# A change to a kernel

A Trainium2 kernel in raw Bass. Each change is traced through the code before it is run; then its result is given, and at the end why.

## The inputs

From the reference program:

~~~python
D_MODEL = 1024
BATCH = 1
SEQ = 128
DEPTH = 1
DEC_BATCH = 1
DEC_SEQ = 512
PAST_LEN = 128
GRID_W = 64
N_FOURIER_GROUPS = 4
FOURIER_GROUP_DIM = 128
D_FOURIER = N_FOURIER_GROUPS * FOURIER_GROUP_DIM
RWKV_HEAD_DIM = 64
D_RWKV = D_MODEL
N_RWKV_HEADS = D_RWKV // RWKV_HEAD_DIM
LORA_W = 64
LORA_A = 64
LORA_G = 128
N_DIR = 2
SHORT_CONV = 3
GN_EPS = 64e-5
N_EXPERTS = 16
CAPACITY_FACTOR = 2
D_EXPERT = 2048
LN_EPS = 1e-5
DEEPNORM_ALPHA = (2.0 * DEPTH) ** 0.25
DEEPNORM_BETA = (8.0 * DEPTH) ** -0.25
IN_WIDTHS = (D_FOURIER, 3 * D_RWKV, N_DIR * LORA_W, N_DIR * LORA_A, LORA_G, D_MODEL, D_MODEL)
D_IN = sum(IN_WIDTHS)
SPLIT_POINTS = tuple(sum(IN_WIDTHS[:i + 1]) for i in range(len(IN_WIDTHS) - 1))
kernel_name = "fnet_rwkv7_ec_moe_diffusion_step"
_drawn_inputs = setup_inputs
def setup_inputs(seed: int = 0) -> dict:
    key = jax.random.key(seed)
    ks = iter(jax.random.split(key, 40))
    nrm = lambda shape, s: jax.random.normal(next(ks), shape, jnp.float32) * s
    D, R, H, N, E, L = D_MODEL, D_RWKV, N_RWKV_HEADS, RWKV_HEAD_DIM, N_EXPERTS, DEPTH
    conv_center = jnp.zeros((SHORT_CONV, 1), jnp.float32).at[SHORT_CONV // 2].set(1.0)
    return {
        "x_prompt": nrm((BATCH, SEQ, D), 1.0),
        "x_sample": nrm((DEC_BATCH, DEC_SEQ, D), 1.0),
        "state_fwd": nrm((DEC_BATCH, L, H, N, N), 0.5),
        "state_bwd": nrm((DEC_BATCH, L, H, N, N), 0.5),
        "c": nrm((DEC_BATCH, D), 1.0),
        "c_ctx": nrm((D,), 1.0),
        "w_ada": nrm((L, D, 6 * D), 0.5 * D ** -0.5),
        "b_ada": nrm((L, 6 * D), 0.02),
        "w_in": nrm((L, D, D_IN), D ** -0.5),
        "conv_w": conv_center + nrm((L, SHORT_CONV, 3 * R), 0.2),
        "w_decay0": jax.random.uniform(next(ks), (L, N_DIR, R), jnp.float32, -6.0, -1.0),
        "w_decay_up": nrm((L, N_DIR, LORA_W, R), 0.1 * LORA_W ** -0.5),
        "a0": nrm((L, N_DIR, R), 0.1),
        "a_up": nrm((L, N_DIR, LORA_A, R), 0.1 * LORA_A ** -0.5),
        "g_up": nrm((L, LORA_G, R), LORA_G ** -0.5),
        "k_k": 0.85 + nrm((L, R), 0.05),
        "k_a": 1.0 + nrm((L, R), 0.05),
        "r_k": nrm((L, H, N), 0.1),
        "gn_g": 1.0 + nrm((L, R), 0.05),
        "gn_b": nrm((L, R), 0.02),
        "w_fo": nrm((L, D_FOURIER, D), D_FOURIER ** -0.5),
        "w_ro": nrm((L, R, D), R ** -0.5),
        "w_out": nrm((L, D, D), DEEPNORM_BETA * D ** -0.5),
        "ln1_g": 1.0 + nrm((L, D), 0.05),
        "ln1_b": nrm((L, D), 0.02),
        "w_router": nrm((L, D, E), D ** -0.5),
        "w_e1": nrm((L, E, D, D_EXPERT), D ** -0.5),
        "w_e3": nrm((L, E, D, D_EXPERT), D ** -0.5),
        "w_e2": nrm((L, E, D_EXPERT, D), DEEPNORM_BETA * D_EXPERT ** -0.5),
        "ln2_g": 1.0 + nrm((L, D), 0.05),
        "ln2_b": nrm((L, D), 0.02),
    }
def setup_inputs(seed=0):
    import zlib
    import numpy as np
    out = dict(_drawn_inputs(seed))
    spreads = {}
    factors = {'state_fwd': 8.0,
     'state_bwd': 8.0,
     'w_decay_up': 7.616,
     'gn_g': 27.6,
     'gn_b': 64.0,
     'ln1_b': 2.833,
     'ln2_b': 2.772}
    for name, (base, spread) in spreads.items():
        noise = np.random.default_rng([zlib.crc32(name.encode()), seed]).standard_normal(out[name].shape)
        drawn = base * np.exp(spread * noise) if base else spread * noise
        out[name] = __import__('jax').numpy.asarray(drawn.astype(out[name].dtype))
    for name, factor in factors.items():
        out[name] = (out[name] * factor).astype(out[name].dtype)
    return out
~~~

## The kernel

This version passes the check below. Parts that the changes do not touch are left out, as marked.

~~~python
from contextlib import ExitStack
import numpy as np
import concourse.bass as bass
from concourse import mybir
F32, F32R, BF16 = mybir.dt.float32, mybir.dt.float32r, mybir.dt.bfloat16
ALU = mybir.AluOpType
ACT = mybir.ActivationFunctionType
P = 128
DM = 1024
KD = DM // P
LAT, CTX = 512, 128
TOK = LAT + CTX
NT = TOK // P
CT = NT - 1
HD = 64
FG = 4
D_IN = 6016
COL_RKV, COL_LORA, COL_GATE = 512, 3584, 3968
NE = 16
DE = 2048
CAP_L, CAP_C = 2 * LAT // NE, 2 * CTX // NE
CAP = CAP_L + CAP_C
FQ = 4
FW = DE // FQ
LEVELS = 7
# ... lines 26 to 31 left out
def shape_constants():
# ... lines 33 to 53 left out
    c["dft_lat"] = np.stack([cl, -sl]).astype(np.float32)
    cx, sx = dft(CTX)
    c["dft_ctx"] = np.concatenate([cx, -sx], 1).astype(np.float32)
    c["iota_slot"] = np.tile(np.arange(1, CAP + 1, dtype=np.float32), (P, 1))
# ... lines 58 to 108 stand in the diff
            sp.dma_start(dch[:, :], d["dft_ch"]).then_inc(s_dft, 16)
# ... lines 110 to 221 stand in the diff
                for t in range(NT):
                    last = pe.matmul(wide[t // 4][:, (t % 4) * 2 * P:(t % 4 + 1) * 2 * P], uT[:, g, t * P:(t + 1) * P],
                                     dch[:, :], start=True, stop=True)
                last.then_inc(s_z, 1)
# ... lines 226 to 232 left out
                                  start=(t + m == 0), stop=(t == CT - 1 and m == 1))
                for m in range(2):
                    last = pe.matmul(out[:, LAT:TOK], z[:, g % 2, CT, m * P:(m + 1) * P], dctx[:, m * P:(m + 1) * P],
                                     start=(m == 0), stop=(m == 1))
# ... lines 237 to 252 stand in the diff
                    act.wait_ge(s_f, g - 1)
                act.activation(z[:, g % 2, 0:CT, :], wide[0][:, :].rearrange("p (t n) -> p t n", t=CT), ACT.Copy)
                act.activation(z[:, g % 2, CT, :], wide[1][:, 0:2 * P], ACT.Copy)
                act.drain().then_inc(s_zs, 1)
def scan_phase(nc, d, ident, hT, lora, spare):
    NG, NPROB = NT, 4
    ORDER = [0, 3, 1, 2, 4]
    PAIRS = ((0, 3), (1, 2), (4,))
    SLOT = {0: 0, 3: 1, 1: 0, 2: 1, 4: 0}
    POS = {g: n for n, g in enumerate(ORDER)}
    rounds = [(gs, l) for gs in PAIRS for l in range(1, LEVELS)]
# ... lines 264 to 275 left out
    parts = [(n // 3, "XUS"[n % 3]) for n in range(3 * CT - 1)]
    latent = lambda dr, n: n if dr == 0 else CT - 1 - n
    with ExitStack() as ctx:
        sb = lambda n, s, dt=F32: ctx.enter_context(nc.sbuf_tensor(n, s, dt))
        sem = lambda n: ctx.enter_context(nc.semaphore(n))
# ... lines 281 to 291 left out
        AR = [[sb(f"AR{m}{n}", [P, NT, 2, P]) for n in range(2)] for m in range(2)]
        K = [sb(f"K{n}", [P, TOK]) for n in range(2)]
        B = [sb(f"B{n}", [P, TOK]) for n in range(2)]
# ... lines 295 to 299 left out
        TT, M = [spare[:, n * NG * NPROB * P:(n + 1) * NG * NPROB * P].rearrange("p (g q n) -> p g q n", g=NG, q=NPROB)
# ... lines 301 to 307 left out
        F = [ctx.enter_context(nc.psum_tensor(f"ps_scan{n}", [P, 1024], F32)) for n in range(4)]
# ... lines 309 to 315 left out
        wide = ((0, LAT), (LAT, TOK))
        s_const, s_masks, s_parps, s_clear = sem("s_scan_const"), sem("s_masks"), sem("s_par_ps"), sem("s_states_clear")
        s_wr, s_wup, s_wg, s_stin = [sem("s_w_rkv0"), sem("s_w_rkv1")], sem("s_w_up"), sem("s_w_g"), sem("s_state_in")
        s_turn, s_kk = sem("s_turn"), sem("s_kk")
        s_cur, s_job, s_free = sem("s_par_cur"), sem("s_front_mm"), sem("s_front_read")
        s_mid, s_sig, s_sq, s_rt = sem("s_conv_mid"), sem("s_sigmoids"), sem("s_k_squared"), sem("s_norm_root")
# ... lines 322 to 328 left out
        s_sp, s_x, s_xs, s_u, s_us, s_sn, s_s = (sem("s_state_scaled"), sem("s_x_mm"), sem("s_x_sb"), sem("s_u_mm"),
# ... lines 330 to 335 left out
        block = ctx.enter_context(nc.Block())
        rows = [("conv_w", 0, 0, 72), ("w_decay0", 1, 0, 16), ("a0", 1, 16, 16), ("k_k", 1, 32, 8), ("k_a", 1, 40, 8),
# ... lines 338 to 351 left out
        def _(sp):
            for name, tile, r0, n in rows:
                a = d[name]
                if name == "r_k":
                    src = a[0].rearrange("(j h) n -> j (h n)", h=2)
# ... lines 357 to 431 left out
            def body(i, m, first, last):
                def tt_start(n):
                    g = ORDER[n]
                    g_.wait_ge(s_am, (i * NG + n + 1) * NPROB)
                    g_.tensor_tensor(TT[:, g, :, :], TT[:, g, :, :], ident[:, :].unsqueeze(1).broadcast_to([P, NPROB, P]), ALU.add).then_inc(s_tt0, 1)
                def m_off(n):
                    g, l = steps[n]
                    g_.wait_ge(s_ms, i * NG + POS[g] + 1)
                    if slot_before[n] is not None:
                        g_.wait_ge(s_z, i * NS + slot_before[n] + 1)
                    for h in range(2):
                        ins = g_.tensor_tensor(Mo[:, SLOT[g], h::2, :], M[:, g, h::2, :], levels[:, :, l, :], ALU.mult)
                    ins.then_inc(s_mo, 1)
                for n in range(NG - 1):
                    tt_start(n)
                m_off(0)
                m_off(1)
                tt_start(NG - 1)
                for n in range(2, NS):
                    m_off(n)
# ... lines 452 to 745 left out
        def _(v):
# ... lines 747 to 886 left out
            def state(i, m, n):
                for dr in range(2):
# ... lines 889 to 891 left out
                    for h in range(2):
                        hs = slice(h * HD, (h + 1) * HD)
                        src, e = b_chain(dr)[hs, 2 * P + h * HD:2 * P + (h + 1) * HD], eT[m][hs, dr, 0, c:c + 1]
                        if c == CT:
                            ins = v.tensor_scalar(Sctx[dr][hs, hs], src, e, None, ALU.mult)
# ... lines 897 to 903 left out
            def body(i, m, first, last):
# ... lines 905 to 941 left out
def merge_phase(nc, d, ident, hT, x1, h2, affT, posT):
    G1, SH2, SC2 = 2 * DM, 3 * DM, 4 * DM
    with ExitStack() as ctx:
        sb = lambda n, s: ctx.enter_context(nc.sbuf_tensor(n, s, F32))
        sem = lambda n: ctx.enter_context(nc.semaphore(n))
        fT, ygT = sb("fourierT", [P, FG, TOK]), sb("ygT", [P, KD, TOK])
# ... lines 948 to 962 left out
        F = [ctx.enter_context(nc.psum_tensor(f"ps_merge{n}", [P, 1024], F32)) for n in range(4)]
        s_w, s_wo, s_vec, s_x = [sem("s_w_merge0"), sem("s_w_merge1")], sem("s_w_out"), sem("s_vec"), sem("s_x_again")
        s_mm, s_gate, s_mt = sem("s_merge_mm"), sem("s_gate_sb"), sem("s_mergedT")
        s_o, s_osb, s_st, s_sd, s_x1 = sem("s_out_mm"), sem("s_mix_added"), sem("s_ln1_var"), sem("s_ln1_std"), sem("s_x1")
# ... lines 967 to 970 left out
        block = ctx.enter_context(nc.Block())
# ... lines 972 to 975 left out
        def _(sp):
# ... lines 977 to 985 left out
            for t in range(NT):
                src = d["x_sample"][0, t * P:(t + 1) * P, :] if t < CT else d["x_prompt"][0]
                sp.dma_start(x1[:, t, :], src).then_inc(s_x, 16)
            for j in range(2):
                for dst, col in ((g1b, G1), (sc2, SC2), (sh2, SH2)):
                    sp.dma_start(dst[j][:, :], d["mod"][j:j + 1, col:col + DM].to_broadcast([P, DM])).then_inc(s_vec, 16)
            sp.dma_start(lng[:, :], d["ln1_g"].to_broadcast([P, DM])).then_inc(s_vec, 16)
            sp.dma_start(lnb[:, :], d["ln1_b"].to_broadcast([P, DM])).then_inc(s_vec, 16)
            with sp.Fori(1, KD // 2) as i:
                for j in range(2):
                    sp.wait_ge(s_mm, 8 * i + 4 * j - 4)
                    load(i, j)
# ... lines 998 to 1004 stand in the diff
                for j in range(2):
                    act.wait_ge(s_mt, 2 * i + j + 1)
                    for n in range(2):
                        act.wait_ge(s_mm, 8 * i + 4 * j + n + 1)
                        act.activation(gate[n][:, :], F[n][:, 0:TOK], ACT.Sigmoid).then_inc(s_gate, 1)
            for t in range(NT):
                act.wait_ge(s_st, t + 1)
                act.activation(mv[:, 2:3], mv[:, 2:3], ACT.Sqrt).then_inc(s_sd, 1)
            for t in range(NT):
                act.wait_ge(s_h2t, t + 1)
                if t >= 2:
                    act.wait_ge(s_lg, t - 1)
                act.activation(h2T[t % 2][:, :, :], F[t % 2][:, :].rearrange("p (k n) -> p k n", k=KD), ACT.Copy).then_inc(s_h2s, 1)
            for t in range(NT):
                act.wait_ge(s_mx, t + 1)
                act.activation(affT[:, t, 0:NE], F[2][:, t * NE:(t + 1) * NE], ACT.Exp, bias=sm[:, 0:1],
                               accum_out=sm[:, 1:2]).then_inc(s_ex, 1)
        @block.tensor
        def _(pe):
# ... lines 1024 to 1065 left out
        def _(v):
# ... lines 1067 to 1128 left out
            v.drain()
            for c0, c1 in ((0, LAT), (LAT, TOK)):
                v.tensor_tensor_scan(pos[:, c0:c1], ones[:, c0:c1], mask[:, c0:c1], float(CAP_L if c0 else 0), ALU.mult, ALU.add)
            v.drain()
# ... lines 1133 to 1139 stand in the diff
        sb = lambda n, s, dt=F32: ctx.enter_context(nc.sbuf_tensor(n, s, dt))
        sem = lambda n: ctx.enter_context(nc.semaphore(n))
        pair = lambda n, s: [sb(f"{n}_{x}", s, F32R) for x in ("hi", "lo")]
        shape = [[P, KD, FW], [P, KD, FW], [P, FK, DM]]
        raw = [sb(f"w{n}_raw", sh) for n, sh in zip((1, 3, 2), shape)]
        wt = [pair(f"w{n}", sh) for n, sh in zip((1, 3, 2), shape)]
        iota, tokid = sb("iota_slot_sb", [P, CAP]), sb("tok_id_sb", [P, NT])
# ... lines 1147 to 1153 stand in the diff
        hT = pair("hiddenT", [P, FK, CAP])
        ye = [sb(f"ye{j}", [CAP, DM + 2]) for j in range(2)]
        psH = [ctx.enter_context(nc.psum_tensor(f"ps_h{j}", [P, 1024], F32)) for j in range(2)]
        psY = ctx.enter_context(nc.psum_tensor("ps_y", [P, 1024], F32))
        psT = ctx.enter_context(nc.psum_tensor("ps_t", [P, 512], F32))
# ... lines 1159 to 1173 stand in the diff
                body(i, False, False)
            body(NR - 1, False, True)
        @block.sync
        def _(sp):
            sp.dma_start(iota[:, :], d["iota_slot"]).then_inc(s_cst, 16)
            sp.dma_start(tokid[:, :], d["tok_id"]).then_inc(s_cst, 16)
            def load(w, i, s):
                e = bass.ds(2 * i + s // FQ, 1)
                q = s % FQ
                src = views[w][:, e, :, q * FW:(q + 1) * FW] if w != W2 else views[w][:, e, q * FK:(q + 1) * FK, :]
# ... lines 1184 to 1187 left out
            def body(i, first, last):
                for s in range(NST):
                    if not (last and s == NST - 1):
                        for w in (W1, W3):
                            sp.wait_ge(s_lo[w], NST * i + s + 1)
                            load(w, i + (s + 1) // NST, (s + 1) % NST)
                    if not (first and s == 0):
                        sp.wait_ge(s_lo[W2], NST * i + s)
                        sp.sem_inc(s_turn, 1)
                    load(W2, i, s)
                    if s == 2 and not first:
                        store(i - 1, 1)
                    if s == FQ + 2:
                        store(i, 0)
# ... lines 1202 to 1208 left out
        def _(act):
# ... lines 1210 to 1219 left out
            def body(i, first, last):
                for s in range(NST):
                    more = not (last and s == NST - 1)
                    if more:
                        high(W1, i, s + 1)
                    act.wait_ge(s_used[W3], NST * i + s + 1)
                    act.wait_ge(s_tr, NST * i + s + 1)
                    act.activation(hs[s % 2][:, :], psH[s % 2][0:CAP, 0:FW], ACT.Sigmoid).then_inc(s_sg, 1)
                    if more:
                        high(W3, i, s + 1)
                    if s == 0 and not first:
                        gated(i - 1, 1)
                    if s == FQ:
                        gated(i, 0)
                    high(W2, i, s)
                    act.wait_ge(s_tr, NST * i + s + 3)
                    act.activation(hT[0][:, :, :], psT[:, 0:FK * CAP].rearrange("p (f c) -> p f c", c=CAP), ACT.Copy).then_inc(s_hth, 1)
            high(W1, 0, 0)
# ... lines 1238 to 1264 stand in the diff
                return pe.matmul(out, x[1][:, k, :], w[0][:, k, ks], start=False, stop=last_, skip_group_check=True)
            def hidden(w, i, s):
                pe.wait_ge(s_lo[w], NST * i + s + 1)
# ... lines 1268 to 1276 stand in the diff
                last.then_inc(s_used[w], 1)
            def turn(i, s):
                pe.wait_ge(s_hh, NST * i + s + 3)
                pe.wait_ge(s_ht, NST * i + s + 1)
                for f in range(FK):
                    last = pe.transpose(psT[:, f * CAP:(f + 1) * CAP], hs[s % 2][:, f * P:(f + 1) * P], ident[0:CAP, 0:CAP])
                last.then_inc(s_tr, 1)
            def output(i, s):
                pe.wait_ge(s_ht, NST * i + s + 2)
                pe.wait_ge(s_lo[W2], NST * i + s + 1)
                if s % FQ == 0:
                    pe.wait_ge(s_ye, 2 * i + s // FQ + 1)
# ... lines 1289 to 1292 left out
                last.then_inc(s_used[W2], 1)
            def body(i, first, last):
                for s in range(NST):
                    before = (i, s - 1) if s else None if first else (i - 1, NST - 1)
                    hidden(W1, i, s)
# ... lines 1298 to 1309 stand in the diff
        @block.vector
        def _(v):
            def low(w, i, s):
                v.wait_ge(s_hi[w], NST * i + s + 1)
                v.tensor_tensor(wt[w][1][:, :, :], raw[w][:, :, :], wt[w][0][:, :, :], ALU.subtract).then_inc(s_lo[w], 1)
            def select(n):
                v.tensor_copy(cur[:, :, :], posT[:, :, bass.ds(2 * n, 2)])
                v.tensor_copy(colv[:, :, :, 0], affT[:, :, bass.ds(2 * n, 2)])
                v.drain()
                v.tensor_tensor(sel_l[:, :, :, :].rearrange("p t e c -> p (t e) c"),
                                iota[:, 0:CAP_L].unsqueeze(1).broadcast_to([P, 2 * CT, CAP_L]),
# ... lines 1321 to 1348 stand in the diff
                    if s == FQ - 1 and not last:
                        select(i + 1)
                    v.wait_ge(s_sg, NST * i + s + 1)
                    v.tensor_tensor(hs[s % 2][:, :], hs[s % 2][:, :], psH[s % 2][0:CAP, 0:FW], ALU.mult)
                    v.drain()
# ... lines 1354 to 1361 stand in the diff
                                    ALU.subtract).then_inc(s_ht, 1)
            v.wait_ge(s_cst, 32)
            for j in range(2):
                v.tensor_copy(colv[:, :, j, 1], tokid[:, :])
                v.sem_inc(s_out[j], 16)
            v.sem_inc(s_hh, 2)
            v.sem_inc(s_tr, 2)
# ... lines 1369 to 1376 stand in the diff
def combine_phase(nc, d):
    G2 = 5 * DM
    ML, MC = NE * CAP_L // P, NE * CAP_C // P
    MT, PER = MC + ML, P // CAP_C
    ROWS = [CT] + list(range(CT))
    with ExitStack() as ctx:
        sb = lambda n, s, dt=F32: ctx.enter_context(nc.sbuf_tensor(n, s, dt))
        sem = lambda n: ctx.enter_context(nc.semaphore(n))
        x1, iota = sb("x1_again", [P, NT, DM]), sb("iota_tok_sb", [P, TOK])
# ... lines 1386 to 1391 left out
        F = [ctx.enter_context(nc.psum_tensor(f"ps_comb{n}", [P, 1024], F32)) for n in range(4)]
        s_t, s_iota = [sem(f"s_ye_tiles{m}") for m in range(MT // 2)], sem("s_iota")
        s_g2, s_vec = sem("s_gate2_ctx"), sem("s_vec2")
        s_hi, s_hot, s_mm, s_rd, s_st, s_sd, s_nm, s_fin, s_out = (
            sem("s_ye_hi"), sem("s_one_hot"), sem("s_comb_mm"), sem("s_comb_read"), sem("s_ln2_var"), sem("s_ln2_std"),
            sem("s_ln2_normed"), sem("s_final"), sem("s_final_out"))
        block = ctx.enter_context(nc.Block())
        @block.sync
        def _(sp):
# ... lines 1401 to 1416 left out
            for n, t in enumerate(ROWS):
                sp.wait_ge(s_fin, n + 1)
                dst = d["y_sample"][0, t * P:(t + 1) * P, :] if t < CT else d["y_prompt"][0]
# ... lines 1420 to 1422 left out
        def _(act):
            for m in range(MT):
                act.wait_ge(s_t[m // 2], 16 * (MC * PER if m < MC else 4))
                act.activation(yh[:, m, :], yt[:, m, 0:DM], ACT.Copy).then_inc(s_hi, 1)
            for n in range(NT):
                act.wait_ge(s_st, n + 1)
                act.activation(mv[:, 2:3], mv[:, 2:3], ACT.Sqrt).then_inc(s_sd, 1)
        @block.tensor
        def _(pe):
            def add(t, m, first, last_):
                at = t % CT
                for n in range(2):
                    for part in (yh, yl):
                        last = pe.matmul(F[at][:, n * 512:(n + 1) * 512], hot[:, m, at * P:(at + 1) * P], part[:, m, n * 512:(n + 1) * 512],
                                         start=first and part is yh, stop=last_ and part is yl)
                return last
            for m in range(MC):
                pe.wait_ge(s_hot, m + 1)
                last = add(CT, m, m == 0, m == MC - 1)
            last.then_inc(s_mm, 1)
            pe.wait_ge(s_rd, 1)
            for ts in ((0, 1), (2, 3)):
                for m in range(MC, MT):
                    pe.wait_ge(s_hot, m + 1)
                    for t in ts:
                        last = add(t, m, m == MC, m == MT - 1)
                last.then_inc(s_mm, 1)
        @block.gpsimd
        def _(g_):
            g_.wait_ge(s_vec, 16 * 4)
            for n, t in enumerate(ROWS):
                g_.wait_ge(s_nm, n + 1)
                g_.tensor_tensor(x1[:, t, :], x1[:, t, :], lng[:, :], ALU.mult)
                g_.drain()
                g_.tensor_tensor(x1[:, t, :], x1[:, t, :], lnb[:, :], ALU.add).then_inc(s_fin, 1)
        @block.vector
        def _(v):
            def split(m):
                v.wait_ge(s_hi, m + 1)
                c0, c1 = (0, LAT) if m >= MC else (LAT, TOK)
# ... lines 1463 to 1468 left out
            for n, t in enumerate(ROWS):
# ... lines 1470 to 1489 left out
                v.tensor_scalar(x1[:, t, :], x1[:, t, :], mv[:, 0:1], mv[:, 3:4], ALU.subtract, ALU.mult).then_inc(s_nm, 1)
def layer(nc, d):
    sb = lambda ctx, n, s: ctx.enter_context(nc.sbuf_tensor(n, s, F32))
    with ExitStack() as whole:
        ident = sb(whole, "ident_sb", [P, P])
        h_both = sb(whole, "h_both", [P, KD * TOK])
        hT = h_both[:, :].rearrange("p (k t) -> p k t", k=KD)
        h2 = h_both[:, :].rearrange("p (t n) -> p t n", t=NT)
# ... lines 1498 to 1511 stand in the diff
          "w_router", "w_e1", "w_e3", "w_e2", "ln2_g", "ln2_b"]
OUTPUTS = [("y_prompt", (1, CTX, DM)), ("y_sample", (1, LAT, DM)), ("new_state_fwd", (1, 1, 16, HD, HD)),
           ("new_state_bwd", (1, 1, 16, HD, HD))]
def kernel(**inputs):
# ... lines 1516 to 1523 left out
    for name, shape in OUTPUTS:
        d[name] = nc.dram_tensor(f"out_{name}", shape, F32, kind="ExternalOutput").ap()
    d["mod"] = nc.dram_tensor("mod_scratch", (2, 6 * DM), F32).ap()
# ... lines 1527 to 1532 stand in the diff
    return tuple(r.results[0][f"out_{name}"] for name, _ in OUTPUTS)
~~~

## The check

Each version is built for the chip and then run in the instruction-level simulator with its race detector on. The run must end, and the outputs must be finite and agree with the reference within bounds. A version can fail by a data race, a semaphore race, a deadlock, NaN or inf, wrong values, a read of memory that it has not written, or a refusal by the build. The simulator fills memory that was never written with NaN and refuses most reads of bytes that still belong to an earlier tile.

## Change 1, to the kernel above

~~~diff
--- before.py
+++ after.py
@@ -58,51 +58,100 @@
     c["iota_tok"] = np.tile(np.arange(TOK, dtype=np.float32), (P, 1))
     c["tok_id"] = (np.arange(P)[:, None] + P * np.arange(NT)[None, :]).astype(np.float32)
     return c
-def front_phase(nc, d, ident, x, hT, lora):
-    CW, CP, NR = 256, 4, 6
-    RW = CP * CW
-    NL = 3 * P
+def modulation_phase(nc, d, ident, x):
+    CW, NCH = 512, 6 * DM // 512
     with ExitStack() as ctx:
         sb = lambda n, s: ctx.enter_context(nc.sbuf_tensor(n, s, F32))
         sem = lambda n: ctx.enter_context(nc.semaphore(n))
         cond, sig, act_c = sb("cond", [2, DM]), sb("cond_sig", [2, DM]), sb("cond_act", [2, DM])
         cT = sb("condT", [P, KD, 2])
-        w_ada = [sb(f"w_ada{j}", [P, KD, RW]) for j in range(2)]
-        bias, mod = sb("b_ada_sb", [P, NR, CW]), sb("mod_sb", [P, NR, CW])
-        head, modT = sb("mod_head", [2, 2, RW]), sb("modT", [P, 2, KD, 2])
+        w = [sb(f"w_ada{j}", [P, KD, CW]) for j in range(2)]
+        bias, mod = sb("b_ada_sb", [2, 6 * DM]), sb("mod_sb", [2, 6 * DM])
+        psT = ctx.enter_context(nc.psum_tensor("ps_condT", [P, 512], F32))
+        ps = [ctx.enter_context(nc.psum_tensor(f"ps_mod{j}", [P, 512], F32)) for j in range(2)]
+        s_cond, s_bias, s_sig, s_act = sem("s_cond"), sem("s_bias"), sem("s_cond_sig"), sem("s_cond_act")
+        s_tr, s_ct = sem("s_cond_tr"), sem("s_condT")
+        s_w, s_mm, s_mod, s_out = [sem("s_wada0"), sem("s_wada1")], sem("s_mod_mm"), sem("s_mod_sb"), sem("s_mod_out")
+        s_id, s_x, s_free = sem("s_ident"), sem("s_x"), [sem("s_mod_free0"), sem("s_mod_free1")]
+        block = ctx.enter_context(nc.Block())
+        w_view = d["w_ada"][0].rearrange("(k p) n -> p k n", p=P)
+        @block.sync
+        def _(sp):
+            sp.dma_start(cond[0:1, :], d["c"]).then_inc(s_cond, 16)
+            sp.dma_start(cond[1:2, :], d["c_ctx"].rearrange("(a n) -> a n", a=1)).then_inc(s_cond, 16)
+            sp.dma_start(ident[:, :], d["ident"]).then_inc(s_id, 16)
+            sp.dma_start(bias[0:1, :], d["b_ada"]).then_inc(s_bias, 16)
+            sp.dma_start(bias[1:2, :], d["b_ada"]).then_inc(s_bias, 16)
+            for j in range(2):
+                sp.dma_start(w[j][:, :, :], w_view[:, :, j * CW:(j + 1) * CW]).then_inc(s_w[j], 16)
+            with sp.Fori(1, NCH // 2) as i:
+                for j in range(2):
+                    sp.wait_ge(s_mm, 2 * i + j - 1)
+                    sp.dma_start(w[j][:, :, :], w_view[:, :, bass.ts(2 * i + j, CW)]).then_inc(s_w[j], 16)
+            for t in range(NT):
+                src = d["x_sample"][0, t * P:(t + 1) * P, :] if t < CT else d["x_prompt"][0]
+                sp.dma_start(x[:, t, :], src).then_inc(s_x, 16)
+            sp.wait_ge(s_mod, 1)
+            sp.dma_start(d["mod"], mod[:, :]).then_inc(s_out, 16)
+            sp.wait_ge(s_out, 16)
+            sp.wait_ge(s_x, 16 * NT)
+        @block.scalar
+        def _(act):
+            act.wait_ge(s_cond, 32)
+            act.activation(sig[:, :], cond[:, :], ACT.Sigmoid).then_inc(s_sig, 1)
+        @block.tensor
+        def _(pe):
+            pe.wait_ge(s_id, 16)
+            pe.wait_ge(s_act, 1)
+            for k in range(KD):
+                last = pe.transpose(psT[:, 2 * k:2 * k + 2], act_c[:, k * P:(k + 1) * P], ident[0:2, 0:2])
+            last.then_inc(s_tr, 1)
+            pe.wait_ge(s_ct, 1)
+            with pe.Fori(0, NCH // 2) as i:
+                for j in range(2):
+                    pe.wait_ge(s_w[j], 16 * i + 16)
+                    pe.wait_ge(s_free[j], i + 1)
+                    for k in range(KD):
+                        last = pe.matmul(ps[j][0:2, :], cT[:, k, :], w[j][:, k, :], start=(k == 0), stop=(k == KD - 1))
+                    last.then_inc(s_mm, 1)
+        @block.vector
+        def _(v):
+            v.wait_ge(s_sig, 1)
+            v.tensor_tensor(act_c[:, :], cond[:, :], sig[:, :], ALU.mult).then_inc(s_act, 1)
+            v.wait_ge(s_tr, 1)
+            v.tensor_copy(cT[:, :, :], psT[:, 0:2 * KD].rearrange("p (k c) -> p k c", c=2)).then_inc(s_ct, 1)
+            v.wait_ge(s_bias, 32)
+            for j in range(2):
+                v.sem_inc(s_free[j], 1)
+            with v.Fori(0, NCH // 2) as i:
+                for j in range(2):
+                    v.wait_ge(s_mm, 2 * i + j + 1)
+                    v.tensor_tensor(mod[:, bass.ts(2 * i + j, CW)], ps[j][0:2, :],
+                                    bias[:, bass.ts(2 * i + j, CW)], ALU.add).then_inc(s_free[j], 1)
+            v.drain().then_inc(s_mod, 1)
+def input_phase(nc, d, ident, x, hT, lora):
+    SH, SC = 0, DM
+    NL = 3 * P
+    with ExitStack() as ctx:
+        sb = lambda n, s: ctx.enter_context(nc.sbuf_tensor(n, s, F32))
+        sem = lambda n: ctx.enter_context(nc.semaphore(n))
+        scale = [sb(f"scale1_{j}", [P, DM]) for j in range(2)]
+        shift = [sb(f"shift1_{j}", [P, DM]) for j in range(2)]
         w_f, w_l = sb("w_in_fourier", [P, KD, FG * P]), sb("w_in_lora", [P, KD, NL])
-        uT = sb("uT", [P, FG, TOK])
-        fT = uT
+        uT, fT = sb("uT", [P, FG, TOK]), sb("fourierT_out", [P, FG, TOK])
         dch, dlat, dctx = sb("dft_ch_sb", [P, 2 * P]), sb("dft_lat_sb", [P, 2, CT, LAT]), sb("dft_ctx_sb", [P, 2 * P])
-        z = x[:, :, :].rearrange("p t n -> p (t n)")[:, 0:4 * NT * P].rearrange("p (s t n) -> p s t n", s=2, t=NT)
+        z = sb("dft_half", [P, 2, NT, 2 * P])
         wide = [ctx.enter_context(nc.psum_tensor(f"ps_in{j}", [P, 1024], F32)) for j in range(4)]
-        ps_mod, ps_small = wide[3][:, 0:512], wide[3][:, 512:1024]
-        s_cond, s_bias, s_id, s_x = sem("s_cond"), sem("s_bias"), sem("s_ident"), [sem(f"s_x{t}") for t in range(NT)]
-        s_sig, s_act, s_ctr, s_ct = sem("s_cond_sig"), sem("s_cond_act"), sem("s_cond_tr"), sem("s_condT")
-        s_wa, s_mm, s_mod = [sem("s_wada0"), sem("s_wada1")], sem("s_mod_mm"), sem("s_mod_sb")
-        s_mtr, s_mt, s_out = sem("s_modT_tr"), sem("s_modT"), sem("s_mod_out")
-        s_w, s_dft = sem("s_w_first"), sem("s_dft")
-        s_tr, s_ht = sem("s_x_tr"), [sem("s_hT_dve"), sem("s_hT_act")]
+        s_mod1, s_w, s_dft = sem("s_mod1"), sem("s_w_first"), sem("s_dft")
+        s_sc, s_h, s_tr, s_ht = sem("s_scale"), sem("s_h_tok"), sem("s_h_tr"), sem("s_hT")
         s_pr, s_prs = sem("s_first_mm"), sem("s_first_sb")
         s_z, s_zs, s_f, s_fs, s_fo = sem("s_dft1_mm"), sem("s_dft1_sb"), sem("s_dft2_mm"), sem("s_dft2_sb"), sem("s_dft_out")
         block = ctx.enter_context(nc.Block())
-        wa_view = d["w_ada"][0].rearrange("(k p) n -> p k n", p=P)
         @block.sync
         def _(sp):
-            def load_ada(r):
-                sp.dma_start(w_ada[r % 2][:, :, :], wa_view[:, :, r * RW:(r + 1) * RW]).then_inc(s_wa[r % 2], 16)
-            sp.dma_start(cond[0:1, :], d["c"]).then_inc(s_cond, 16)
-            sp.dma_start(cond[1:2, :], d["c_ctx"].rearrange("(a n) -> a n", a=1)).then_inc(s_cond, 16)
-            sp.dma_start(ident[:, :], d["ident"]).then_inc(s_id, 16)
-            for t in range(NT):
-                src = d["x_sample"][0, t * P:(t + 1) * P, :] if t < CT else d["x_prompt"][0]
-                sp.dma_start(x[:, t, :], src).then_inc(s_x[t], 16)
-            load_ada(0)
-            load_ada(1)
-            b_view = d["b_ada"].rearrange("a (r c n) -> (a c) r n", c=CP, n=CW)
-            for c in range(CP):
-                for j in range(2):
-                    sp.dma_start(bias[32 * c + j:32 * c + j + 1, :, :], b_view[c:c + 1, :, :]).then_inc(s_bias, 16)
+            for j in range(2):
+                sp.dma_start(scale[j][:, :], d["mod"][j:j + 1, SC:SC + DM].to_broadcast([P, DM])).then_inc(s_mod1, 16)
+                sp.dma_start(shift[j][:, :], d["mod"][j:j + 1, SH:SH + DM].to_broadcast([P, DM])).then_inc(s_mod1, 16)
             w = d["w_in"][0].rearrange("(k p) n -> p k n", p=P)
             sp.dma_start(w_f[:, :, :], w[:, :, 0:FG * P]).then_inc(s_w, 16)
             sp.dma_start(w_l[:, :, :], w[:, :, COL_LORA:COL_LORA + NL]).then_inc(s_w, 16)
@@ -110,112 +159,52 @@
             sp.dma_start(dctx[:, :], d["dft_ctx"]).then_inc(s_dft, 16)
             for m in range(2):
                 sp.dma_start(dlat[:, m, :, :], d["dft_lat"][m].rearrange("(a p) n -> p a n", p=P)).then_inc(s_dft, 16)
-            for r in range(2, NR):
-                sp.wait_ge(s_mm, r - 1)
-                load_ada(r)
-            sp.wait_ge(s_mod, NR)
-            for c in range(CP):
-                for j in range(2):
-                    dst = d["mod"].rearrange("a (r c n) -> a c r n", c=CP, n=CW)[j, c:c + 1, 2:NR, :]
-                    sp.dma_start(dst, mod[32 * c + j:32 * c + j + 1, 2:NR, :]).then_inc(s_out, 16)
             for g in range(FG):
                 sp.wait_ge(s_fs, g + 1)
                 sp.dma_start(d["fT"][:, g, :], fT[:, g, :]).then_inc(s_fo, 16)
-            sp.wait_ge(s_out, 16 * 2 * CP)
             sp.wait_ge(s_fo, 16 * FG)
-        def modulated(eng, k):
-            for c0, c1, j in ((0, LAT, 0), (LAT, TOK, 1)):
-                src, dst = wide[k % 3][:, c0:c1], hT[:, k, c0:c1]
-                if k % 2 == 0:
-                    ins = eng.tensor_scalar(dst, src, modT[:, 1, k, j:j + 1], modT[:, 0, k, j:j + 1], ALU.mult, ALU.add)
-                else:
-                    ins = eng.activation(dst, src, ACT.Identity, scale=modT[:, 1, k, j:j + 1], bias=modT[:, 0, k, j:j + 1])
-            return ins
         @block.vector
         def _(v):
-            v.wait_ge(s_sig, 1)
-            v.tensor_tensor(act_c[:, :], cond[:, :], sig[:, :], ALU.mult).then_inc(s_act, 1)
-            v.wait_ge(s_ctr, 1)
-            v.tensor_copy(cT[:, :, :], ps_small[:, 0:2 * KD].rearrange("p (k c) -> p k c", c=2)).then_inc(s_ct, 1)
-            v.wait_ge(s_bias, 16 * 2 * CP)
-            def biased(r):
-                v.wait_ge(s_mm, r + 1)
-                for c in range(CP):
-                    rows = slice(32 * c, 32 * c + 2)
-                    dst = head[:, r, c * CW:(c + 1) * CW] if r < 2 else mod[rows, r, :]
-                    ins = v.tensor_tensor(dst, ps_mod[rows, 0:CW], bias[rows, r, :], ALU.add)
-                ins.then_inc(s_mod, 1)
-            biased(0)
-            biased(1)
-            v.wait_ge(s_mtr, 1)
-            turned = ps_small[:, 64:64 + 4 * KD].rearrange("p (m k c) -> p m k c", m=2, c=2)
-            v.tensor_copy(modT[:, 0, :, :], turned[:, 0, :, :])
-            v.tensor_scalar(modT[:, 1, :, :], turned[:, 1, :, :], 1.0, None, ALU.add).then_inc(s_mt, 1)
-            v.wait_ge(s_mt, 1)
-            for k in range(0, KD, 2):
+            v.wait_ge(s_mod1, 64)
+            for j in range(2):
+                v.tensor_scalar(scale[j][:, :], scale[j][:, :], 1.0, None, ALU.add).then_inc(s_sc, 1)
+            v.wait_ge(s_sc, 2)
+            for t in range(NT):
+                v.tensor_tensor(x[:, t, :], x[:, t, :], scale[t // CT][:, :], ALU.mult)
+            v.drain()
+            for t in range(NT):
+                v.tensor_tensor(x[:, t, :], x[:, t, :], shift[t // CT][:, :], ALU.add)
+            v.drain().then_inc(s_h, 1)
+            for k in range(KD):
                 v.wait_ge(s_tr, k + 1)
-                modulated(v, k).then_inc(s_ht[0], 1)
+                v.tensor_copy(hT[:, k, :], wide[k % 4][:, 0:TOK]).then_inc(s_ht, 1)
             for g in range(FG):
                 v.wait_ge(s_pr, g + 1)
-                v.tensor_copy(uT[:, g, :], wide[g % 3][:, 0:TOK]).then_inc(s_prs, 1)
-            for r in range(2, NR):
-                biased(r)
+                v.tensor_copy(uT[:, g, :], wide[g % 4][:, 0:TOK]).then_inc(s_prs, 1)
             for g in range(FG):
                 v.wait_ge(s_f, g + 1)
                 v.tensor_copy(fT[:, g, :], wide[2 + g % 2][:, 0:TOK]).then_inc(s_fs, 1)
         @block.tensor
         def _(pe):
-            def turn_x(k):
-                if k >= 3:
-                    pe.wait_ge(s_ht[(k - 3) % 2], (k - 3) // 2 + 1)
+            pe.wait_ge(s_h, 1)
+            for k in range(KD):
+                if k >= 4:
+                    pe.wait_ge(s_ht, k - 3)
                 for t in range(NT):
-                    if k == 0:
-                        pe.wait_ge(s_x[t], 16)
-                    last = pe.transpose(wide[k % 3][:, t * P:(t + 1) * P], x[:, t, k * P:(k + 1) * P], ident[:, :])
+                    last = pe.transpose(wide[k % 4][:, t * P:(t + 1) * P], x[:, t, k * P:(k + 1) * P], ident[:, :])
                 last.then_inc(s_tr, 1)
-            def modulation(r):
-                pe.wait_ge(s_wa[r % 2], 16 * (r // 2) + 16)
-                if r >= 1:
-                    pe.wait_ge(s_mod, r)
-                for k in range(KD):
-                    for c in range(CP):
-                        last = pe.matmul(ps_mod[32 * c:32 * c + 2, 0:CW], cT[:, k, :], w_ada[r % 2][:, k, c * CW:(c + 1) * CW],
-                                         start=(k == 0), stop=(k == KD - 1))
-                last.then_inc(s_mm, 1)
-            pe.wait_ge(s_id, 16)
-            pe.wait_ge(s_act, 1)
-            for k in range(KD):
-                last = pe.transpose(ps_small[:, 2 * k:2 * k + 2], act_c[:, k * P:(k + 1) * P], ident[0:2, 0:2])
-            last.then_inc(s_ctr, 1)
-            for k in range(3):
-                turn_x(k)
-            pe.wait_ge(s_ct, 1)
-            modulation(0)
-            modulation(1)
-            pe.wait_ge(s_mod, 2)
-            for m in range(2):
-                for k in range(KD):
-                    o = 64 + (m * KD + k) * 2
-                    last = pe.transpose(ps_small[:, o:o + 2], head[:, m, k * P:(k + 1) * P], ident[0:2, 0:2])
-            last.then_inc(s_mtr, 1)
-            for k in range(3, KD):
-                turn_x(k)
-            for n in range(2):
-                pe.wait_ge(s_ht[n], KD // 2)
+            pe.wait_ge(s_ht, KD)
             pe.wait_ge(s_w, 32)
             for n in range(FG + 3):
-                if n >= 3:
-                    pe.wait_ge(s_prs, n - 2)
+                if n >= 4:
+                    pe.wait_ge(s_prs, n - 3)
                 w = w_f[:, :, n * P:(n + 1) * P] if n < FG else w_l[:, :, (n - FG) * P:(n - FG + 1) * P]
                 for c0, c1 in ((0, LAT), (LAT, TOK)):
                     for k in range(KD):
-                        last = pe.matmul(wide[n % 3][:, c0:c1], w[:, k, :], hT[:, k, c0:c1], start=(k == 0), stop=(k == KD - 1))
+                        last = pe.matmul(wide[n % 4][:, c0:c1], w[:, k, :], hT[:, k, c0:c1], start=(k == 0), stop=(k == KD - 1))
                 last.then_inc(s_pr, 1)
-            for r in range(2, NR):
-                modulation(r)
             pe.wait_ge(s_dft, 64)
             pe.wait_ge(s_prs, FG + 3)
-            pe.wait_ge(s_mod, NR)
             for g in range(FG):
                 if g >= 1:
                     pe.wait_ge(s_zs, g)
@@ -237,16 +226,10 @@
                 last.then_inc(s_f, 1)
         @block.scalar
         def _(act):
-            act.wait_ge(s_cond, 32)
-            act.activation(sig[:, :], cond[:, :], ACT.Sigmoid).then_inc(s_sig, 1)
-            act.wait_ge(s_mt, 1)
-            for k in range(1, KD, 2):
-                act.wait_ge(s_tr, k + 1)
-                modulated(act, k).then_inc(s_ht[1], 1)
             for n, f in enumerate((ACT.Tanh, ACT.Copy, ACT.Sigmoid)):
                 act.wait_ge(s_pr, FG + n + 1)
                 act.wait_ge(s_prs, FG + n)
-                act.activation(lora[n][:, :], wide[(FG + n) % 3][:, 0:TOK], f).then_inc(s_prs, 1)
+                act.activation(lora[n][:, :], wide[(FG + n) % 4][:, 0:TOK], f).then_inc(s_prs, 1)
             for g in range(FG):
                 act.wait_ge(s_z, g + 1)
                 if g >= 2:
@@ -998,7 +981,8 @@
             for t in range(NT):
                 sp.wait_ge(s_h2, t + 1)
                 sp.dma_start(d["x1"][t * P:(t + 1) * P, :], x1[:, t, :]).then_inc(s_x1, 16)
-            sp.wait_ge(s_x1, 16 * NT)
+                sp.dma_start(d["h2"][t * P:(t + 1) * P, :], h2[:, t, :]).then_inc(s_x1, 16)
+            sp.wait_ge(s_x1, 2 * 16 * NT)
         @block.scalar
         def _(act):
             with act.Fori(0, KD // 2) as i:
@@ -1133,7 +1117,7 @@
             v.tensor_tensor(pos[:, :], pos[:, :], mask[:, :], ALU.mult).then_inc(s_pos, 1)
             v.wait_ge(s_pt, 1)
             v.tensor_copy(posT[:, :, 0:NE], F[2][:, 512:512 + NT * NE].rearrange("p (t e) -> p t e", t=NT))
-def expert_phase(nc, d, ident, h2, affT, posT):
+def expert_phase(nc, d, ident, affT, posT):
     NST, FK, NR = 2 * FQ, FW // P, NE // 2
     W1, W3, W2 = range(3)
     with ExitStack() as ctx:
@@ -1147,7 +1131,8 @@
         cur, colv = sb("slot_cur", [P, NT, 2]), sb("gate_tok", [P, NT, 2, 2])
         sel_l, sel_c = sb("sel_lat", [P, CT, 2, CAP_L]), sb("sel_ctx", [P, 2, CAP_C])
         xT = [pair(f"xT{j}", [P, KD, CAP]) for j in range(2)]
-        xN = pair("xT_next", [P, KD, CAP])
+        slot_tok = [sb(f"slot_tok{j}", [CAP, 1], mybir.dt.uint32) for j in range(2)]
+        xg = [sb(f"x_gathered{j}", [CAP, DM]) for j in range(2)]
         gt = [sb(f"gate_slot{j}", [CAP, 2]) for j in range(2)]
         gN = sb("gate_slot_next", [CAP, 2])
         hs = [sb(f"hidden{j}", [CAP, FW]) for j in range(2)]
@@ -1159,15 +1144,16 @@
         psG = ctx.enter_context(nc.psum_tensor("ps_gather", [P, 512], F32))
         s_raw, s_hi, s_lo = [[sem(f"s_w{n}_{x}") for n in (1, 3, 2)] for x in ("landed", "hi", "split")]
         s_used = [sem("s_w1_used"), sem("s_w3_used"), sem("s_w2_used")]
-        s_cst, s_turn = sem("s_moe_const"), sem("s_load_turn")
-        s_sel, s_ga, s_xt, s_x1 = sem("s_sel"), sem("s_gather_mm"), sem("s_gathered"), sem("s_xT1")
+        s_cst, s_turn, s_fetch = sem("s_moe_const"), sem("s_load_turn"), sem("s_fetch_turn")
+        s_sel, s_id, s_ids, s_xtr, s_xt = sem("s_sel"), sem("s_slot_mm"), sem("s_slot_tok"), sem("s_x_turned"), sem("s_xT")
+        s_xg = [sem("s_x_gathered0"), sem("s_x_gathered1")]
         s_sg, s_hh, s_tr, s_hth, s_ht, s_ye = (sem("s_sigmoid"), sem("s_hidden"), sem("s_hidden_tr"),
                                                sem("s_hiddenT_hi"), sem("s_hiddenT"), sem("s_ye"))
         s_out = [sem("s_ye_out0"), sem("s_ye_out1")]
         block = ctx.enter_context(nc.Block())
         views = [d["w_e1"][0].rearrange("e (k p) f -> p e k f", p=P), d["w_e3"][0].rearrange("e (k p) f -> p e k f", p=P),
                  d["w_e2"][0].rearrange("e (f p) n -> p e f n", p=P)]
-        NG_ = KD // 2
+        KA = 6
         def rounds(eng, body):
             body(0, True, False)
             with eng.Fori(1, NR - 1) as i:
@@ -1238,27 +1224,39 @@
             high(W3, 0, 0)
             rounds(act, body)
             gated(NR - 1, 1)
+        @block.gpsimd
+        def _(g_):
+            def fetch(n):
+                g_.wait_ge(s_ids, n + 1)
+                g_.sem_inc(s_fetch, 1)
+                for j in range(2):
+                    g_.indirect_dma_start(out=xg[j][:, :], out_offset=None, in_=d["h2"],
+                                          in_offset=bass.IndirectOffsetOnAxis(ap=slot_tok[j][:, 0:1], axis=0)).then_inc(s_xg[j], 16)
+            def body(i, first, last):
+                if not last:
+                    fetch(i + 1)
+            fetch(0)
+            rounds(g_, body)
         @block.tensor
         def _(pe):
-            def gather(n, m):
-                if m == 0:
-                    pe.wait_ge(s_sel, n + 1)
+            def slots(n):
+                pe.wait_ge(s_sel, n + 1)
+                for j in range(2):
+                    o = KA * CAP + 2 * j
+                    for t in range(CT):
+                        pe.matmul(psG[0:CAP_L, o:o + 2], sel_l[:, t, j, :], colv[:, t, j, :], start=(t == 0), stop=(t == CT - 1))
+                    last = pe.matmul(psG[CAP_L:CAP, o:o + 2], sel_c[:, j, :], colv[:, CT, j, :], start=True, stop=True)
+                last.then_inc(s_id, 1)
+            def turn_x(n, j):
+                pe.wait_ge(s_xg[j], 16 * n + 16)
+                if j == 0:
+                    pe.wait_ge(s_ids, n + 1)
                 else:
-                    pe.wait_ge(s_xt, NG_ * n + m)
-                for a in range(2):
-                    k = 2 * m + a
-                    out = psG[:, a * 2 * CAP:(a + 1) * 2 * CAP].rearrange("p (e c) -> p e c", e=2)
-                    for t in range(CT):
-                        pe.matmul(out[:, :, 0:CAP_L], h2[:, t, k * P:(k + 1) * P], sel_l[:, t, :, :],
-                                  start=(t == 0), stop=(t == CT - 1))
-                    last = pe.matmul(out[:, :, CAP_L:CAP], h2[:, CT, k * P:(k + 1) * P], sel_c[:, :, :], start=True, stop=True)
-                if m == NG_ - 1:
-                    for j in range(2):
-                        o = 4 * CAP + 2 * j
-                        for t in range(CT):
-                            pe.matmul(psG[0:CAP_L, o:o + 2], sel_l[:, t, j, :], colv[:, t, j, :], start=(t == 0), stop=(t == CT - 1))
-                        last = pe.matmul(psG[CAP_L:CAP, o:o + 2], sel_c[:, j, :], colv[:, CT, j, :], start=True, stop=True)
-                last.then_inc(s_ga, 1)
+                    pe.wait_ge(s_xt, 2 * n + 1)
+                for k in range(KD):
+                    out = psG[:, k * CAP:(k + 1) * CAP] if k < KA else psT[:, (FK + k - KA) * CAP:(FK + k - KA + 1) * CAP]
+                    last = pe.transpose(out, xg[j][:, k * P:(k + 1) * P], ident[0:CAP, 0:CAP])
+                last.then_inc(s_xtr, 1)
             def split_product(out, x, w, k, ks, first, last_):
                 pe.matmul(out, x[0][:, k, :], w[0][:, k, ks], start=first, stop=False, skip_group_check=True)
                 pe.matmul(out, x[0][:, k, :], w[1][:, k, ks], start=False, stop=False, skip_group_check=True)
@@ -1268,9 +1266,9 @@
                 if w == W1:
                     pe.wait_ge(s_hh, NST * i + s + 1)
                     if s == 0:
-                        pe.wait_ge(s_xt, NG_ * (i + 1))
+                        pe.wait_ge(s_xt, 2 * i + 1)
                     if s == FQ:
-                        pe.wait_ge(s_x1, i + 1)
+                        pe.wait_ge(s_xt, 2 * i + 2)
                 out = psH[s % 2][0:CAP, 0:FW] if w == W1 else psH[s % 2][0:CAP, FW:2 * FW]
                 for k in range(KD):
                     last = split_product(out, xT[s // FQ], wt[w], k, slice(0, FW), k == 0, k == KD - 1)
@@ -1298,12 +1296,15 @@
                     if before:
                         turn(*before)
                     hidden(W3, i, s)
-                    if s >= FQ and not last:
-                        gather(i + 1, s - FQ)
+                    if s == FQ and not last:
+                        slots(i + 1)
+                    if s >= NST - 2 and not last:
+                        turn_x(i + 1, s - NST + 2)
                     if before:
                         output(*before)
-            for m in range(NG_):
-                gather(0, m)
+            slots(0)
+            for j in range(2):
+                turn_x(0, j)
             rounds(pe, body)
             turn(NR - 1, NST - 1)
             output(NR - 1, NST - 1)
@@ -1321,28 +1322,28 @@
                                 cur[:, 0:CT, :].rearrange("p t e -> p (t e)").unsqueeze(2).broadcast_to([P, 2 * CT, CAP_L]), ALU.is_equal)
                 v.tensor_tensor(sel_c[:, :, :], iota[:, CAP_L:CAP].unsqueeze(1).broadcast_to([P, 2, CAP_C]),
                                 cur[:, CT, :].unsqueeze(2).broadcast_to([P, 2, CAP_C]), ALU.is_equal).then_inc(s_sel, 1)
-            def gathered(n, m):
-                v.wait_ge(s_ga, NG_ * n + m + 1)
-                src = psG[:, 0:4 * CAP].rearrange("p (k e c) -> p k e c", k=2, e=2)
-                ks = slice(2 * m, 2 * m + 2)
-                for j, dst in enumerate((xT[0], xN)):
-                    v.tensor_copy(dst[0][:, ks, :], src[:, :, j, :])
-                v.drain()
-                for j, dst in enumerate((xT[0], xN)):
-                    ins = v.tensor_tensor(dst[1][:, ks, :], src[:, :, j, :], dst[0][:, ks, :], ALU.subtract)
-                if m == NG_ - 1:
-                    v.tensor_copy(gt[0][:, :], psG[0:CAP, 4 * CAP:4 * CAP + 2])
-                    ins = v.tensor_copy(gN[:, :], psG[0:CAP, 4 * CAP + 2:4 * CAP + 4])
+            def chosen(n):
+                v.wait_ge(s_id, n + 1)
+                ids = [psG[0:CAP, KA * CAP + 2 * j:KA * CAP + 2 * j + 2] for j in range(2)]
+                v.wait_ge(s_ye, 2 * n + 1)
+                v.tensor_copy(slot_tok[0][:, :], ids[0][:, 1:2])
+                v.tensor_copy(slot_tok[1][:, :], ids[1][:, 1:2])
+                v.tensor_copy(gt[0][:, :], ids[0])
+                v.tensor_copy(gN[:, :], ids[1]).then_inc(s_ids, 1)
+            def turned(n, j):
+                v.wait_ge(s_xtr, 2 * n + j + 1)
+                parts = ((slice(0, KA), psG[:, 0:KA * CAP]), (slice(KA, KD), psT[:, FK * CAP:(FK + KD - KA) * CAP]))
+                for ks, src in parts:
+                    v.tensor_copy(xT[j][0][:, ks, :], src.rearrange("p (k c) -> p k c", c=CAP))
+                v.drain()
+                for ks, src in parts:
+                    ins = v.tensor_tensor(xT[j][1][:, ks, :], src.rearrange("p (k c) -> p k c", c=CAP), xT[j][0][:, ks, :], ALU.subtract)
                 ins.then_inc(s_xt, 1)
             def body(i, first, last):
                 for s in range(NST):
                     more = not (last and s == NST - 1)
                     if more:
                         low(W1, i, s + 1)
-                    if s == 1:
-                        v.wait_ge(s_used[W3], NST * i + 1)
-                        v.tensor_copy(xT[1][0][:, :, :], xN[0][:, :, :])
-                        v.tensor_copy(xT[1][1][:, :, :], xN[1][:, :, :]).then_inc(s_x1, 1)
                     if s == 2:
                         v.wait_ge(s_ye, 2 * i + 1)
                         v.tensor_copy(gt[1][:, :], gN[:, :])
@@ -1354,8 +1355,10 @@
                     v.tensor_tensor(hs[s % 2][:, :], hs[s % 2][:, :], psH[s % 2][0:CAP, FW:2 * FW], ALU.mult).then_inc(s_hh, 1)
                     if more:
                         low(W3, i, s + 1)
-                    if s >= FQ and not last:
-                        gathered(i + 1, s - FQ)
+                    if s == FQ and not last:
+                        chosen(i + 1)
+                    if s >= NST - 2 and not last:
+                        turned(i + 1, s - NST + 2)
                     low(W2, i, s)
                     v.wait_ge(s_hth, NST * i + s + 1)
                     v.tensor_tensor(hT[1][:, :, :], psT[:, 0:FK * CAP].rearrange("p (f c) -> p f c", c=CAP), hT[0][:, :, :],
@@ -1369,8 +1372,9 @@
             v.sem_inc(s_ht, 1)
             v.sem_inc(s_ye, 1)
             select(0)
-            for m in range(NG_):
-                gathered(0, m)
+            chosen(0)
+            for j in range(2):
+                turned(0, j)
             low(W1, 0, 0)
             low(W3, 0, 0)
             rounds(v, body)
@@ -1498,14 +1502,13 @@
         affT, posT = sb(whole, "affT", [P, NT, NE]), sb(whole, "posT", [P, NT, NE])
         with ExitStack() as mixer:
             x1 = sb(mixer, "x1", [P, NT, DM])
+            modulation_phase(nc, d, ident, x1)
             with ExitStack() as lo:
                 lora = [sb(lo, f"lora{n}", [P, TOK]) for n in range(3)]
-                first = nc.free_semaphores[0]
-                front_phase(nc, d, ident, x1, hT, lora)
-                nc.sync.sem_clear(range(first, nc.free_semaphores[0]))
+                input_phase(nc, d, ident, x1, hT, lora)
                 scan_phase(nc, d, ident, hT, lora, x1[:, :, :].rearrange("p t n -> p (t n)"))
             merge_phase(nc, d, ident, hT, x1, h2, affT, posT)
-        expert_phase(nc, d, ident, h2, affT, posT)
+        expert_phase(nc, d, ident, affT, posT)
         combine_phase(nc, d)
 INPUTS = ["x_prompt", "x_sample", "state_fwd", "state_bwd", "c", "c_ctx", "w_ada", "b_ada", "w_in", "conv_w", "w_decay0",
           "w_decay_up", "a0", "a_up", "g_up", "k_k", "k_a", "r_k", "gn_g", "gn_b", "w_fo", "w_ro", "w_out", "ln1_g", "ln1_b",
@@ -1527,6 +1530,7 @@
     d["fT"] = nc.dram_tensor("fourierT_scratch", (P, FG, TOK), F32).ap()
     d["yg"] = nc.dram_tensor("ygT_scratch", (P, KD, TOK), F32).ap()
     d["x1"] = nc.dram_tensor("x1_scratch", (TOK, DM), F32).ap()
+    d["h2"] = nc.dram_tensor("h2_scratch", (TOK, DM), F32).ap()
     d["ye"] = nc.dram_tensor("ye_scratch", (NE * CAP, DM + 2), F32).ap()
     layer(nc, d)
     r = run_bass_kernel_spmd(nc, [arrays], core_ids=[0])
~~~

### Trace

1. The diff in order.
   - `front_phase` splits into `modulation_phase` (`w[j]`, `bias`, `mod`, `psT`, `ps[j]`; `s_mm`, `s_free`, `s_w`) and `input_phase` (`scale`, `shift`, `z`, `fT`, `wide[0..3]`; `s_sc`, `s_h`, `s_tr`, `s_ht`, `s_prs`).
   - `merge_phase` also stores `h2` to `d["h2"]`; the final `s_x1` wait is doubled.
   - `expert_phase` drops `xN`, `s_ga`, `s_x1`, and adds `slot_tok`, `xg`, `s_id`, `s_ids`, `s_xtr`, `s_xg`, `s_fetch`.
   - A GpSimd queue issues indirect gathers.
   - On PE, `gather` becomes `slots` at `s == FQ` and `turn_x` at `s` = 6, 7. On Vector, `gathered` becomes `chosen` and `turned`.
   - `layer` drops the `sem_clear`. `d["h2"]` is declared as (TOK, DM).

2. Modulation loop. SP at i=1, j=0 waits `s_mm` >= 1, the end of the first use of `w[0]`; at i=5, j=1 it waits 10, the matmuls of i=4, j=1. PE waits `s_free[j]` >= i+1: Vector seeds 1 and adds one per trip. At i=0 the seed serves, at i=3 the third add has been made, at i=5 the fifth. `v.drain().then_inc(s_mod, 1)` precedes the DMA of `mod`, and SP waits on `s_out`. Closed.

3. Input phase. Is a `wide` bank overwritten early? Transpose k=4 waits `s_ht` >= 1 and k=7 waits 4, the copies of banks k-4. The projections wait `s_ht` >= KD; n=4 waits `s_prs` >= 1 and n=6 waits 3. ScalarE's `s_prs` increments follow its wait on FG+n, so counts 5 to 7 come in order. The scale is ready through `s_sc` >= 2, and the multiply and add on `x` have a drain between them. Closed on the printed lines; lines 226 to 232 are left out.

4. Merge. Each of 5 tiles posts two DMAs of 16, so 160 = `2 * 16 * NT`. Whether `s_h2` follows the write of `h2` is decided in left-out lines. `d["h2"]` is written here before the expert phase reads it.

5. Semaphores without the `sem_clear`. Printed names give 15 + 14 = 29 against 31 in the old front, and 30 against 26 in the expert phase. Whether the pool wraps to used numbers depends on left-out names and on the builder, so this stays open and carries little weight.

6. Expert space. PSUM: `psH` 4 banks, `psY` 2, `psT` 1, `psG` 1, total 8. `psG` uses columns to 484 and `psT` to 480, both within 512. SBUF grows by 8192 for `xg` less 5120 for `xN`, about 3 KiB. Bytes: weights 147456, `h_both` 20480, `xT` 10240, `ye` 8208, `xg` 8192, `hs` 4096, `hT` 2560, the rest about 4 KiB: near 205 KB, against about 212992 usable by the Trainium skill's "SBUF" page. It fits.

7. Gather buffers. Can `fetch(n)` overwrite `xg` under PE? It waits `s_ids` >= n+1, set by `chosen(n)`, which waits `s_id` from `slots(n)`, which PE issues after `turn_x(n-1, 1)`; matmuls complete in order by the Trainium skill's "TensorE" page. `slot_tok` is rewritten by `chosen(n)` after the same point, and `turn_x(n-1, j)` had waited for both gathers. Indirect DMA from GpSimd is legal. Closed.

8. The new wait in `chosen`: `v.wait_ge(s_ye, 2 * n + 1)`. What count does each call need, and who supplies it? Vector seeds one with `v.sem_inc(s_ye, 1)`. The body of `gated` is left out, but the waits that remain fix its rate. PE's `output` waits `2 * i + s // FQ + 1` at `s % FQ == 0`: (0,0) needs 1, the seed; (0,4) needs 2, the seed and `gated(0, 0)`; (1,0) needs 3, with `gated(0, 1)`. Vector's `s == 2` wait, `2 * i + 1`, needs 3 at i=1, before `gt[1]` is replaced. So one increment per `gated` call: 1, then 2 after `gated(0, 0)`, then 3 after `gated(0, 1)`.

9. `chosen` by hand. n=0: threshold 1, the seed stands before `select(0)` and `chosen(0)`, so it passes. n=1 is called in Vector's round 0 at `s == FQ` = 4, with threshold 3. By then only `gated(0, 0)` can come: ScalarE calls it at its own `s == FQ` of round 0, giving 2. The third count needs `gated(0, 1)`, which ScalarE calls as `gated(i - 1, 1)` with i=1, at `s == 0` of round 1. Middle trip n=4: threshold 9 in round 3, where the count reaches 1 + 2*3 + 1 = 8. Last, n=7: 15 in round 6, where 14 is available.

10. Can `gated(0, 1)` come while Vector waits? It covers expert 1 of the pair, steps 4 to 7. Those steps need `hs` from Vector at `s` = 5, 6, 7 and `low(W1, 0, 6)`, all after the stopped `chosen(1)` in Vector's program. PE step 5 can run `hidden(W1, 0, 5)` and `hidden(W3, 0, 5)`, whose splits are done, but `output(0, 4)` waits for `low(W2, 0, 4)` and the `s_ht` of step 4, which come after `chosen(1)` on Vector. ScalarE at step 4 has passed `gated(0, 0)`, does `high(W2, 0, 4)`, copies `hT[0]`, then stops in step 5 for its splits' consumers. Nothing else printed increments `s_ye`. Vector waits for ScalarE's round 1, and ScalarE for Vector's round 0: a cycle on every schedule.

11. `psT` shared. `turn_x` at PE steps 6 and 7 writes `psT` columns 320 to 479 with no wait on the `s_ht` of the preceding `turn`, whose columns 0 to 319 ScalarE and Vector may still be reading. The bytes are disjoint but the bank is the same, and the Trainium skill's "PSUM" page counts a collision by bank and quadrant. `hidden(W3, 0, 6)` in front of it waits only for `low(W3, 0, 6)`, earlier in Vector's step 5 than the `psT` read. This is a possible bank conflict, but first at step 6 of round 0, past the stop at step 4. The prologue's `turn_x(0, 0)` and `turn_x(0, 1)` have no earlier `psT` reader beyond `turned(0, 0)`, covered by `s_xt` >= 1.

12. Weighing. The `s_ye` threshold is one too high for a call made in the middle of the preceding round, and it stops round 0 whatever the timing. The `psT` bank sharing and the missing clear rank below it: one lies later, the other cannot be settled here. The forecast is that Vector stops in `chosen(1)` at a count of 2 against 3, and the run never ends.

Verdict before the run: it deadlocks (chance of passing: 4 in 100).

### Result

The version deadlocked.

~~~text
DeadlockException: Deadlock detected!
simulate(): machine quiescent with 13 timeline(s) still parked — deadlock:
  Core 0: DVE waits for ACT, ACT waits for SP, SP waits for DVE.
  The program has branches, so an instruction said to be still to come may never run.
  Core 0: DVE is stuck at I-12196 (TensorCopy, kernel.py:1329): s_ye (Sem241) is 2 and must be >= 3. ACT I-9622 (Activation, kernel.py:1205) would add 1, but comes 33 instructions after I-9555, where ACT is stuck; 4 more instructions would add to it.
  Core 0: ACT is stuck at I-9555 (EventSemaphore, just before kernel.py:1200): s_w2_landed (Sem216) is 80 and must be >= 96. SP I-9214 (DMACopy, kernel.py:1170) would add 16, but comes 1 instruction after I-9213, 
~~~

## Trying a fix

Steps 8 to 10 found this fault: DVE parks at kernel.py:1329 with `s_ye` at 2 against 3. Only expert 0 must be finished there. Also mended: Sem241 plus two `s_out` and 17 combine semaphores passes 255, settling step 5; step 11's shared bank is ordered.

~~~diff
--- before.py
+++ after.py
@@ -1294,4 +1294,8 @@
                     before = (i, s - 1) if s else None if first else (i - 1, NST - 1)
                     hidden(W1, i, s)
+                    if s == 0 and not first:
+                        pe.wait_ge(s_xt, 2 * i + 2)
+                    if s == NST - 1 and not last:
+                        pe.wait_ge(s_xt, 2 * i + 3)
                     if before:
                         turn(*before)
@@ -1299,8 +1303,8 @@
                     if s == FQ and not last:
                         slots(i + 1)
+                    if before:
+                        output(*before)
                     if s >= NST - 2 and not last:
                         turn_x(i + 1, s - NST + 2)
-                    if before:
-                        output(*before)
             slots(0)
             for j in range(2):
@@ -1326,5 +1330,4 @@
                 v.wait_ge(s_id, n + 1)
                 ids = [psG[0:CAP, KA * CAP + 2 * j:KA * CAP + 2 * j + 2] for j in range(2)]
-                v.wait_ge(s_ye, 2 * n + 1)
                 v.tensor_copy(slot_tok[0][:, :], ids[0][:, 1:2])
                 v.tensor_copy(slot_tok[1][:, :], ids[1][:, 1:2])
@@ -1357,4 +1360,5 @@
                         low(W3, i, s + 1)
                     if s == FQ and not last:
+                        v.wait_ge(s_ye, 2 * i + 2)
                         chosen(i + 1)
                     if s >= NST - 2 and not last:
@@ -1503,8 +1507,10 @@
         with ExitStack() as mixer:
             x1 = sb(mixer, "x1", [P, NT, DM])
+            first = nc.free_semaphores[0]
             modulation_phase(nc, d, ident, x1)
             with ExitStack() as lo:
                 lora = [sb(lo, f"lora{n}", [P, TOK]) for n in range(3)]
                 input_phase(nc, d, ident, x1, hT, lora)
+                nc.sync.sem_clear(range(first, nc.free_semaphores[0]))
                 scan_phase(nc, d, ident, hT, lora, x1[:, :, :].rearrange("p t n -> p (t n)"))
             merge_phase(nc, d, ident, hT, x1, h2, affT, posT)
~~~

`gated(i, 0)` brings `s_ye` to 2i+2, before `gt[0]` is replaced; the seed needs no wait in the prologue. `output` before `turn_x` supplies the `s_ht` wait, and two `s_xt` waits hold `turn` until `turned` has read `psT`; each awaited step precedes its waiter, so no cycle appears. The restored clear covers both new phases' semaphores if the builder hands them out in order, as the base relied on. Indirect gathers and left-out semaphore use remain the risk. Chance of passing: 77 in 100.

The patched version passed the check.

The run confirms that `2 * i + 2` is a count that arrives in time; a chip was not tried. The patch cures the fault and keeps the gathers. The `s_xt` waits and the moved `turn_x` order step 11's shared bank, and the restored clear takes back two deleted lines. Neither was tested alone, so the run does not show that either was needed: "settling step 5" is a guess, since it assumes that numbers are handed out in order and start again at the earliest freed ones; more semaphores in left-out lines would only raise the count.

## Why change 1 failed

The deciding rule comes from the code: a wait cannot ask for a count whose increment depends on a later instruction of the waiting engine. Before the change no such wait was needed. Vector overwrote `gt[0]` in `gathered` at `s` = 7, behind PE's `gather(i + 1, 3)`; PE had by then passed the `s_ye` wait of `output(i, 4)`, which needs `gated(i, 0)`. `slots` at `s == FQ` comes before that `output`, so the earlier `chosen` needs a wait of its own, for that same count. On a chip the unpatched version would hang too, since the waits and increments are the program's own; not run.

The trace in hindsight. The forecast was right. Step 9 decided it: threshold 3 against 2, in round 0 at `s` = 4; 9 against 8 and 15 against 14 also recount. Step 8 inferred one increment per `gated` call though that body is left out; the value 2 agrees. Step 10 is false where ScalarE "stops in step 5 for its splits' consumers": it stops on `s_w2_landed`, 80 against 96, and the cycle runs through SP, which the step omits. Step 11's `psT` bank sharing was not reached; the patched version orders it, but no run shows whether the check would have refused it. Step 4's left-out `s_h2` brought no fault, since the patched version passed with the same merge phase. Step 5's semaphore reuse stays open: the patched version passed with the clear restored, and no run got past the deadlock without it.

To carry over. When a wait is added, count the increments available at that call, seed included, and check that none of those needed depends on a later instruction of the waiting engine.
